# A change to a kernel

A Trainium2 kernel in raw Bass. Each change is traced through the code before it is run; then its result is given, and at the end why.

## The inputs

From the reference program:

~~~python
D_MODEL = 1024
BATCH = 1
SEQ = 512
DEPTH = 2
N_A_LAYERS = DEPTH // 2
N_B_LAYERS = DEPTH - N_A_LAYERS
SSM_GROUP = 16
SSM_GROUPS = D_MODEL // SSM_GROUP
SSM_STATE = 64
SSM_CHUNK = 128
DT_MIN = 1e-3
DT_MAX = 1e-1
HEAD_DIM = 64
N_HEADS = D_MODEL // HEAD_DIM
N_KV_HEADS = N_HEADS // 4
GQA_GROUP = N_HEADS // N_KV_HEADS
WINDOW = 128
ATTN_BLOCK = 128
ROPE_THETA = 500000.0
ROT_DIM = HEAD_DIM // 4
D_FF = 4 * D_MODEL
PLE_DIM = 256
RMS_EPS = 1e-6
NEG_INF = -1e30
RET_HEADS = 8
RET_DK = 64
RET_DV = 128
RET_CHUNK = 128
CONV_W = 1024
CONV_K = 3
MLA_HEADS = 8
MLA_NOPE = 128
MLA_ROPE = 64
MLA_DV = 128
Q_LORA = 384
KV_LORA = 256
ROPE_BASE = 10000.0
EPS = 1e-6
N_EVEN = (DEPTH + 1) // 2
N_ODD = DEPTH // 2
RET_QK = RET_HEADS * RET_DK
RET_V = RET_HEADS * RET_DV
EVEN_SPLITS = (RET_QK, RET_QK, RET_V, RET_V, CONV_W, CONV_W, CONV_W, CONV_W)
EVEN_IN = sum(EVEN_SPLITS)
EVEN_MIX = RET_V + CONV_W
MLA_QK = MLA_NOPE + MLA_ROPE
MLA_V = MLA_HEADS * MLA_DV
def setup_inputs(seed=0):
    out = dict(first_inputs(seed))
    for name, value in second_inputs(seed + 1).items():
        if name != "x":
            out[name + "_2"] = value
    return out
def setup_inputs(seed=0):
    import zlib
    import numpy as np
    out = dict(_drawn_inputs(seed))
    spreads = {}
    factors = {'norm_mix': 3.442,
     'ssm_lambda_re': 8.0,
     'kv_norm': 5.161,
     'attn_sinks': 3.323,
     'norm_ple': 8.0,
     'post_norm_2': 2.852,
     'even_conv_b_2': 8.0,
     'ret_gn_2': 5.016,
     'q_a_norm_2': 8.0,
     'kv_a_norm_2': 4.708}
    for name, (base, spread) in spreads.items():
        noise = np.random.default_rng([zlib.crc32(name.encode()), seed]).standard_normal(out[name].shape)
        drawn = base * np.exp(spread * noise) if base else spread * noise
        out[name] = __import__('jax').numpy.asarray(drawn.astype(out[name].dtype))
    for name, factor in factors.items():
        out[name] = (out[name] * factor).astype(out[name].dtype)
    return out
~~~

## The kernel

This version passes the check below. Parts that the changes do not touch are left out, as marked.

~~~python
from contextlib import ExitStack
import numpy as np
import concourse.bass as bass
from concourse import mybir
F32 = mybir.dt.float32
FR = mybir.dt.float32r
I32 = mybir.dt.int32
ALU = mybir.AluOpType
ACT = mybir.ActivationFunctionType
AX_X = mybir.AxisListType.X
P = 128
TOK = 512
D = 1024
KT = D // P
# ... lines 15 to 17 left out
EPS = 1e-6
NEG = -1e30
GR, GH, NST = 64, 16, 64
ST = P // GH
NC = TOK // ST
# ... lines 23 to 27 left out
HD, NKV, GQA, WIN = 64, 4, 4, 128
# ... lines 29 to 32 left out
RING = 4
# ... lines 34 to 45 left out
S0, SEG0, OUT0, NSTR, SEGS = {}, {}, {}, {}, {}
_s = _g = _o = 0
for _name, _n, _k in PHASES:
    S0[_name], SEG0[_name], OUT0[_name], NSTR[_name], SEGS[_name] = _s, _g, _o, _n, _k
# ... lines 50 to 52 left out
XT = {}
# ... lines 54 to 57 left out
    XT[_name] = _x
# ... lines 59 to 79 left out
class Chain:
# ... lines 81 to 84 left out
    def link(self, ins):
        ins.then_inc(self.sem, 1)
        self.n += 1
        self.eng.wait_ge(self.sem, self.now())
    def each(self, i, per):
        self.at, self.first = (i, per), self.n
# ... lines 91 to 93 left out
def program(nc, a):
    with ExitStack() as top:
# ... lines 96 to 99 left out
        ps = top.enter_context(nc.psum_tensor("ps", [P, 8, 512], F32))
        NRM, SX, SY, SZ = 4, 5, 6, 7
# ... lines 102 to 141 left out
        with ExitStack() as p0:
            X = {"P": tuple(area(p0, "P" + part, [P, 2, TOK], FR) for part in "hl")}
# ... lines 144 to 148 left out
        sq = area(main, "sq", [P, TOK])
        acc = area(main, "acc", [P, TOK])
        std = area(main, "std", [P, TOK])
        rstd = area(main, "rstd", [P, TOK])
        cols = area(main, "cols", [P, 64])
# ... lines 154 to 156 left out
        with ExitStack() as st:
# ... lines 158 to 170 left out
            with ExitStack() as st2:
# ... lines 172 to 174 left out
                sgr = area(st2, "sgr", [P, KT, TOK])
                cu = area(st2, "cu", [P, TOK + 2])
                cy = area(st2, "cy", [P, TOK])
# ... lines 178 to 201 left out
        lo_ready = sem("lo_ready")
        seg_done = sem("seg_done")
        evac = sem("evac")
        x_hi = sem("x_hi")
        x_lo = sem("x_lo")
        to_act = sem("to_act")
        to_dve = sem("to_dve")
        ssq_ready = sem("ssq_ready")
        sq_used = sem("sq_used")
        sq_made = sem("sq_made")
        nrm_ps = sem("nrm_ps")
        nrm_std = sem("nrm_std")
# ... lines 214 to 233 left out
        rk_ps, rs_ps, rk_sb, rs_sb, rkv_ps, rpv, r_ps, r_out = (
            sem(n) for n in ("rk_ps", "rs_ps", "rk_sb", "rs_sb", "rkv_ps", "rpv", "r_ps", "r_out"))
        def C(name):
            return cst[:, CC[name]]
        def gain(name, m):
            return gp[:, GC[name].start + m:GC[name].start + m + 1]
        eps = C("eps")
# ... lines 241 to 243 left out
        MSCALE = float(MN + MR) ** -0.5
        LAT_K = {"qb": 3, "kvb": 2}
        p_raw = tab[:, M8 - 16:M8, :].rearrange("p (k a) c -> p k (a c)", k=2)
        squares = (sq, cy)
# ... lines 248 to 267 left out
            for t in lags:
                eng.dma_start(T[GH * (ST - 1 - t):P, half, GH * t:GH * (t + 1), :], kst[0:GH * (t + 1), half, :, :]).then_inc(toep[half], 16)
        def out_place(sl):
            return (G if sl // 2 % 2 == 0 else E)[:, sl % 2, :, :]
        def output_matrices(eng, ch, sl, scratch):
            gs = slice(sl * SG, (sl + 1) * SG)
            return matrices(eng, ch, out_place(sl).rearrange("p g n -> p (g n)"), scratch, pwr, pwi, 1, by_group(bC[:, 0, :]), by_group(bC[:, 1, :]), gs, ALU.subtract)
# ... lines 275 to 281 stand in the diff
        def _(sp):
            sp.dma_start(lam[:, :, :], a["lam"]).then_inc(in_lam, 16)
            sp.dma_start(cst[:, :], a["cst"]).then_inc(in_cst, 16)
            sp.dma_start(gp[:, :], a["gp"]).then_inc(in_cst, 16)
            sp.dma_start(bB[:, :, :], a["bc"][:, 0:2, :]).then_inc(in_bc, 16)
            sp.dma_start(u[:, :, :], a["xch"]).then_inc(in_x, 16)
            sp.dma_start(gch[:, :], a["gch"]).then_inc(in_d, 16)
# ... lines 289 to 311 left out
            def next_strip(i, r):
                sp.wait_ge(lo_ready, RING * i + (r - RING + 1))
# ... lines 314 to 318 left out
            sp.wait_ge(seg_done, SEG0["glu"])
# ... lines 320 to 330 left out
        def _(pool):
            nc.gpsimd.memset(T[:, :, :, :], 0.0).then_inc(t_zero, 1)
            def low_strip(i, r):
                pool.wait_ge(hi_ready, RING * i + r + 1)
                for part in range(4):
                    cc = slice(part * D // 4, (part + 1) * D // 4)
                    last = nc.gpsimd.tensor_tensor(wlo[:, r, cc], raw[:, r, cc], whi[:, r, cc].bitcast(F32), ALU.subtract)
                last.then_inc(lo_ready, 1)
            low_strip(0, 0)
            for k in range(2):
                pool.wait_ge(x_hi, XT["p0"] + k + 1)
                nc.gpsimd.tensor_tensor(X["P"][1][:, k, :], p_raw[:, k, :], X["P"][0][:, k, :].bitcast(F32), ALU.subtract).then_inc(x_lo, 1)
# ... lines 343 to 348 left out
        def _(act):
            ch = Chain(act, act_ch)
            got = [0]
            nrm = [0]
            xs = [0]
            def split_strip(t, seg, slot=None, turn=None):
                if slot is None:
                    slot, turn = t % RING, t // RING + 1
                act.wait_ge(raw_in[slot], 16 * turn)
                if not isinstance(seg, int) or seg > 0:
                    act.wait_ge(seg_done, seg)
                nc.scalar.activation(whi[:, slot, :], raw[:, slot, :], ACT.Copy).then_inc(hi_ready, 1)
            def ahead(name, l):
                t = S0[name] + l + LEAD
                if t < NS:
                    split_strip(t, SEG0[name] + SEGS[name] * l)
            def ahead_loop(name, i, j):
                t = S0[name] + j + LEAD
                split_strip(None, SEG0[name] + SEGS[name] * j + SEGS[name] * RING * i, t % RING, t // RING + 1 + i)
            def answer(ins):
                ins.then_inc(to_dve, 1)
            def asked():
                got[0] += 1
                act.wait_ge(to_act, got[0])
            def high(dst, m, src, scale=None):
                if scale is None:
                    nc.scalar.activation(X[dst][0][:, m, :], src, ACT.Copy).then_inc(x_hi, 1)
# ... lines 376 to 385 stand in the diff
            act.wait_ge(in_cst, 32)
            nc.scalar.activation(tab[:, 5, :], tab[:, 1, :], ACT.Exp)
            nc.scalar.activation(tab[:, 6, :], tab[:, 4, :], ACT.Sin)
            ch.link(nc.scalar.activation(tab[:, 7, :], tab[:, 4, :], ACT.Abs))
            nc.scalar.activation(tab[:, 8, :], tab[:, 7, :], ACT.Sin, bias=C("halfpi"), scale=-1.0).then_inc(tabs, 1)
            act.wait_ge(in_x, 16)
            nc.scalar.activation(S[:, :, :], u[:, :, :], ACT.Square).then_inc(sq_x, 1)
            act.wait_ge(sq_x, 1)
            act.wait_ge(in_d, 48)
            for g in range(GR):
                last = nc.scalar.activation(u[:, g, :], u[:, g, :], ACT.Copy, scale=gch[:, g:g + 1])
            last.then_inc(u_gain, 1)
            def rotations(q):
                gs = slice(q * GQ, (q + 1) * GQ)
                act.wait_ge(turns, q + 1)
                nc.scalar.activation(Wsn[:, gs, :], Wc[:, gs, :], ACT.Sin, scale=C("turn"))
                ch.link(nc.scalar.activation(Wc[:, gs, :], Wc[:, gs, :], ACT.Abs))
                nc.scalar.activation(Wc[:, gs, :], Wc[:, gs, :], ACT.Sin, bias=C("halfpi"), scale=-2 * PI_IN).then_inc(w_ready, 1)
# ... lines 404 to 406 left out
            nc.scalar.activation(ssum[:, 1, :], ssum[:, 0, :], ACT.Sqrt, bias=eps, scale=1.0 / D).then_inc(std_x, 1)
            for sl in range(NSL):
# ... lines 409 to 420 left out
                nc.scalar.copy(vsb[:, :], ps[:, SX, :]).then_inc(v_sb, 1)
# ... lines 422 to 438 left out
            def feature_highs(pair):
                act.wait_ge(yt_ps, pair + 1)
                nc.scalar.activation(X["B"][0][:, 2 * pair:2 * pair + 2, :].rearrange("p m (c t) -> p m c t", t=ST), features, ACT.Copy).then_inc(x_hi, 2)
# ... lines 442 to 456 left out
            ahead("proj0", 0)
            ahead("proj0", 1)
            feature_highs(3)
            asked()
            ch.link(nc.scalar.activation(rcos[:, :], rsin[:, :], ACT.Abs))
            nc.scalar.activation(rsin[:, :], rsin[:, :], ACT.Sin)
            answer(nc.scalar.activation(rcos[:, :], rcos[:, :], ACT.Sin, bias=C("halfpi"), scale=-1.0))
            for m in range(KT):
                ahead("glu", 2 * m)
                ahead("glu", 2 * m + 1)
                o = OUT0["glu"] + 2 * m
                act.wait_ge(seg_done, SEG0["glu"] + 2 * m + 1)
                answer(nc.scalar.activation(sg[:, :], ps[:, o % RING, :], ACT.Sigmoid))
                asked()
                high("A", m, h[:, m, :], gain("mlp0", m))
                answer(nc.scalar.activation(sq[:, :], h[:, m, :], ACT.Square))
            def mlp(layer):
                root(D)
                for kind, c in (("up", 0), ("up", 1), ("down", 0), ("up", 2), ("down", 1), ("up", 3), ("down", 2), ("down", 3)):
                    name = f"{kind}{layer}_{c}"
                    if kind == "up":
                        dst = X[HIDDEN[layer][c % 2]][0]
                        with act.Fori(0, 8 // RING) as i:
                            for j in range(RING):
                                ahead_loop(name, i, j)
                                act.wait_ge(evac, OUT0[name] + RING * i + j + 1)
# ... lines 483 to 489 left out
                    else:
                        for m in range(KT):
                            ahead(name, m)
                            act.wait_ge(evac, OUT0[name] + m + 1)
                            high("B", m, h[:, m, :], gain(f"ple{layer}", m))
                            answer(nc.scalar.activation(sq[:, :], h[:, m, :], ACT.Square))
            def gate(layer):
                ahead(f"gate{layer}", 0)
                root(D)
                for m in range(KT):
                    act.wait_ge(evac, OUT0[f"gate{layer}"] + m + 1)
# ... lines 501 to 506 stand in the diff
                        high("C", m, h[:, m, :], gain("mix1", m))
                    else:
                        high("C", m, h[:, m, :], finpre[:, m:m + 1])
                        nc.scalar.activation(cy[:, :], h[:, m, :], ACT.Square, scale=gain("fin", m))
                    answer(nc.scalar.activation(sq[:, :], h[:, m, :], ACT.Square))
            mlp(0)
            gate(0)
            act.wait_ge(seg_done, SEG0["kv"])
            act.wait_ge(x_lo, XT["kvq"] + 16)
# ... lines 516 to 522 stand in the diff
            for j in range(2):
                act.wait_ge(vt_ps, j + 1)
                nc.scalar.copy(v1[:, :, j * P:(j + 1) * P], ps[:, NRM, :].rearrange("p (n d) -> p n d", n=NB)).then_inc(vt_done, 1)
            act.dma_start(sq[:, :], a["p"][1, :, 0, :]).then_inc(in_p, 16)
            act.dma_start(acc[:, :], a["p"][1, :, 1, :]).then_inc(in_p, 16)
            def exp1(un):
                b, q0 = un // 2 % 2, 16 * (un % SLOTS)
                sink = gain("sink", un // 4 * 2 + b)
                asked()
                for n in range(2):
                    nc.scalar.activation(sm1[:, un % SLOTS, n, :], sm1[:, un % SLOTS, n, :], ACT.Exp, bias=cols[:, q0 + 4 + n:q0 + 5 + n],
                                         scale=float(HD) ** -0.5, accum_out=cols[:, q0 + 6 + n:q0 + 7 + n])
                answer(nc.scalar.activation(cols[:, q0 + 8:q0 + 10], cols[:, q0 + 4:q0 + 6], ACT.Exp, bias=sink))
            exp1(0)
            exp1(1)
            for un in range(U1):
# ... lines 539 to 542 left out
                if un % 4 == 1 and un > 4:
                    m = un // 4 - 1
                    act.wait_ge(o_ps, m + 1)
                    high("A", m, ps[:, SX + m % 2, :])
                if un % 4 == 2 and un // 4 + 2 < NSTR["q"]:
                    ahead("q", un // 4 + 2)
            act.wait_ge(o_ps, KT)
            high("A", KT - 1, ps[:, SX + (KT - 1) % 2, :])
            act.wait_ge(in_p, 48)
            for k in range(2):
                high("C", k, (sq, acc)[k][:, :])
            for m in range(KT):
                ahead("wo", m)
                act.wait_ge(evac, OUT0["wo"] + m + 1)
                high("B", m, h[:, m, :], gain("mlp1", m))
                answer(nc.scalar.activation(sq[:, :], h[:, m, :], ACT.Square))
            for l in range(2):
                ahead("proj1", l)
# ... lines 561 to 572 stand in the diff
                act.wait_ge(vt_ps, n + 1)
                nc.scalar.copy(dst[:, :, m * P:(m + 1) * P], ps[:, bank, :].rearrange("p (n d) -> p n d", n=NB)).then_inc(vt_done, 1)
            for m in range(8):
                ahead("even", 8 + m)
                if m:
                    value(2 + m - 1, v2, m - 1)
            value(2 + 7, v2, 7)
            for m in range(8):
                ahead("even", 16 + m)
                act.wait_ge(evac, E0 + 16 + m + 1)
                nc.scalar.activation(sgr[:, m, :], ev[:, m % 2, :], ACT.Silu).then_inc(silu_done, 1)
            def head_squares(hh):
                act.wait_ge(r_ps, hh + 1)
                nc.scalar.activation(sq[:, :], ps[:, (SZ, SY)[hh % 2], :], ACT.Square).then_inc(ssq_ready, 1)
            for t in range(8):
                jp = t // 2
                ahead("even", 24 + 4 * t)
                if t % 2:
                    head_squares(2 * jp)
                ahead("even", 24 + 4 * t + 1)
                if t % 2:
                    root(P)
                    head_squares(2 * jp + 1)
                ahead("even", 24 + 4 * t + 2)
                asked()
                answer(nc.scalar.activation(cy[:, :], cu[:, 0:TOK], ACT.Identity, bias=gain("cb", t), scale=gain("cw", t)))
                if t % 2:
                    act.wait_ge(r_out, 2 * jp + 1)
                    root(P)
                ahead("even", 24 + 4 * t + 3)
                act.wait_ge(evac, E0 + 24 + 4 * t + 4)
                answer(nc.scalar.activation(sg[:, :], ev[:, 0, :], ACT.Silu))
                asked()
                high("A", t, cy[:, :])
            act.wait_ge(seg_done, SEG0["eout"])
            for hh in range(RH):
                act.wait_ge(r_out, hh + 1)
                high("C", hh, sgr[:, hh, :])
            def post(name):
                for m in range(KT):
                    for l in ((2 * m, 2 * m + 1) if name == "eout" else (m,)):
                        ahead(name, l)
                    act.wait_ge(evac, OUT0[name] + m + 1)
                    answer(nc.scalar.activation(sq[:, :], (ybuf if name == "eout" else ybuf3)[:, m, :], ACT.Square))
# ... lines 617 to 622 stand in the diff
                if m >= 2:
                    act.wait_ge(sq_used, m - 1)
# ... lines 625 to 631 stand in the diff
                high("L", m, kn[:, m, :], gain("qa", m) if m < 3 else gain("kva", m - 3))
                answer(nc.scalar.activation(sq[:, :], kn[:, m, :], ACT.Square))
                if m == 2:
                    root(QL)
            for l in range(NSTR["qb"]):
                ahead("qb", l)
            root(KL)
            for l in range(NSTR["kvb"]):
                ahead("kvb", l)
            for m in range(8):
                value(10 + m, v3, m, (SZ, NRM)[m % 2])
            def exp3(un):
                n, q0 = (un % NB + 1) * P, 8 * (un % SLOTS)
                asked()
                answer(nc.scalar.activation(sm3[:, un % SLOTS, 0:n], sm3[:, un % SLOTS, 0:n], ACT.Exp, bias=cols[:, q0 + 1:q0 + 2],
                                            scale=MSCALE, accum_out=cols[:, q0 + 2:q0 + 3]))
            def gates(m):
                act.wait_ge(evac, OUT0["mgate"] + m + 1)
# ... lines 650 to 652 left out
            for un in range(U3):
# ... lines 654 to 660 left out
                if un % NB == 1 and un > NB:
                    act.wait_ge(o_out, un // NB)
                    high("C", un // NB - 1, sg[:, :])
                if un % NB == 2:
                    ahead("mgate", un // NB)
            gates(MH - 1)
            act.wait_ge(o_out, MH)
            high("C", MH - 1, sg[:, :])
            post("oout")
            assert xs[0] == XT["oo"] + 8
        @block.tensor
        def _(pe):
            nrm = [0]
            def product(slot, k, bank, xh, xl, first, last):
                w = slice(k * P, (k + 1) * P)
                out = ps[:, bank, :]
                nc.tensor.matmul(out, whi[:, slot, w], xh, start=first, stop=False)
                nc.tensor.matmul(out, whi[:, slot, w], xl, start=False, stop=False)
                return nc.tensor.matmul(out, wlo[:, slot, w], xh, start=False, stop=last)
            def short_strip(name, l, per, k_tiles, x, xt, x0=0, banks=None):
                slot = (S0[name] + l) % RING
                pe.wait_ge(lo_ready, S0[name] + l + 1)
                for q in range(per):
                    o = OUT0[name] + per * l + q
                    bank = o % RING if banks is None else banks[q]
                    if o >= RING:
                        pe.wait_ge(evac, o - RING + 1)
                    for k in range(k_tiles):
                        pe.wait_ge(x_lo, xt + x0 + k + 1)
                        last = product(slot, q * k_tiles + k, bank, X[x][0][:, x0 + k, :], X[x][1][:, x0 + k, :], k == 0, k == k_tiles - 1)
                    last.then_inc(seg_done, 1)
# ... lines 692 to 707 left out
            for sl in range(NSL):
# ... lines 709 to 718 left out
                for g in range(SG):
                    last = nc.tensor.matmul(ps[:, SX, g * NC:(g + 1) * NC], ET[:, g, :], u[:, sl * SG + g, :], start=True, stop=True)
# ... lines 721 to 742 left out
            def features_of(pair):
                pe.wait_ge(yg_ready, 2 * pair + 2)
                if pair:
                    pe.wait_ge(x_lo, XT["y"] + 2 * pair)
                for t in range(ST):
                    last = nc.tensor.transpose(ps[:, SY + t // 4, t % 4 * P:(t % 4 + 1) * P], yt[:, pair % 2, t, :, :].rearrange("p g h -> p (g h)"), C("ident"))
# ... lines 749 to 757 left out
            short_strip("proj0", 0, 4, 2, "P", XT["p0"], banks=(0, 1, NRM, SX))
            features_of(3)
            def strip(name, l, j, x, xt, step=1, each=None):
                slot, bank = (S0[name] + j) % RING, (OUT0[name] + j) % RING
                pe.wait_ge(lo_ready, S0[name] + l + 1)
                pe.wait_ge(evac, OUT0[name] + l - RING + 1)
                for k in range(KT):
                    if j == 0:
                        pe.wait_ge(x_lo, xt + step * k + 1)
                    last = product(slot, k, bank, X[x][0][:, k, :], X[x][1][:, k, :], k == 0, k == KT - 1)
# ... lines 768 to 773 stand in the diff
                    pe.wait_ge(lo_ready, S0[name] + l + 1)
                    pe.wait_ge(evac, OUT0[name] + l)
                for k in (2 * part, 2 * part + 1):
                    last = product(slot, k, NRM, X[x][0][:, k, :], X[x][1][:, k, :], k == 0, k == KT - 1)
                if part == 3:
                    last.then_inc(seg_done, 1)
            def add_squares(k):
                pe.wait_ge(sq_made, k + 1)
                last = nc.tensor.matmul(ps[:, NRM, :], C("ones"), squares[k % 2][:, :], start=(k == 0), stop=(k == KT - 1))
                last.then_inc(sq_used if k < KT - 1 else nrm_ps, 1)
            def strips(name, x, xt, step=1, n=8, between=None):
                if between is None:
                    with pe.Fori(0, n // RING) as i:
                        for j in range(RING):
                            strip(name, RING * i + j, j, x, xt, step)
                else:
                    for l in range(n):
                        strip(name, l, l, x, xt, step)
                        if l == 0:
                            between()
            def norm(src=None, bank=NRM):
                nrm[0] += 1
                pe.wait_ge(ssq_ready, nrm[0])
                nc.tensor.matmul(ps[:, bank, :], C("ones"), acc[:, :] if src is None else src, start=True, stop=True).then_inc(nrm_ps, 1)
            def mlp(layer):
                for kind, c in (("up", 0), ("up", 1), ("down", 0), ("up", 2), ("down", 1), ("up", 3), ("down", 2), ("down", 3)):
                    if kind == "up":
                        strips(f"up{layer}_{c}", MLP_IN[layer], XT[f"mlp{layer}"], between=None if c else norm)
                    else:
                        strips(f"down{layer}_{c}", HIDDEN[layer][c % 2], XT[f"hid{layer}_{c}"])
                strips(f"gate{layer}", "B", XT[f"gate{layer}"], between=norm)
            def partners(n, perm, src, bank):
                nc.tensor.matmul(ps[:, bank, :], C(perm), src, start=True, stop=True).then_inc(rope_ps, 1)
            def transposes(src, bank, n=NB):
                for k in range(n):
                    last = nc.tensor.transpose(ps[:, bank, k * P:(k + 1) * P], src[:, k * P:(k + 1) * P], C("ident"))
                return last
# ... lines 811 to 817 stand in the diff
            partners(1, "perm1", kv1[:, 1, :], SY)
            for j in range(2):
                if j:
                    pe.wait_ge(vt_done, j)
                transposes(kv1[:, 2 + j, :], NRM).then_inc(vt_ps, 1)
            partners(2, "perm1", q1[:, 0, :], SZ)
            pe.wait_ge(vt_done, 2)
            for part in range(4):
                strip_part("q", 1, part, "C")
# ... lines 827 to 836 left out
            def values1(un):
# ... lines 838 to 842 left out
                if un % 4 == 0 and m >= 2:
                    pe.wait_ge(x_lo, XT["o"] + m - 1)
                for k in range(2):
                    n = un % 2 * 2 + k
                    for kb in range(2):
# ... lines 848 to 850 left out
                        last = nc.tensor.matmul(ps[r, SX + m % 2, n * P:(n + 1) * P], v, pt1[:, un % 2, (2 * k + kb) * P:(2 * k + kb + 1) * P],
# ... lines 852 to 856 left out
            for un in range(U1):
                m = un // 4
                if m + 2 < KT:
                    strip_part("q", m + 2, un % 4, "C")
                if un % 4 == 0 and m + 1 < KT:
                    pe.wait_ge(rope_done, 3 + m)
                    pe.wait_ge(evac, OUT0["q"] + m + 2)
# ... lines 864 to 869 left out
                for k in range(4):
                    last = nc.tensor.transpose(ps[:, 2 + un % 2, k * P:(k + 1) * P], sm1[:, un % SLOTS, k // 2, k % 2 * P:(k % 2 + 1) * P], C("ident"))
                last.then_inc(pt_ps, 1)
                if un:
                    values1(un - 1)
            values1(U1 - 1)
            strips("wo", "A", XT["o"])
            for l in range(2):
                short_strip("proj1", l, 4, 2, "C", XT["p1"])
# ... lines 879 to 889 stand in the diff
                    pe.wait_ge(rope_done, 10 + m - 1)
                partners(10 + m, "perm2", (q2 if m < 4 else k2)[:, m % 4, :], SX + m % 2)
                if m:
                    pe.wait_ge(evac, OUT0["even"] + 8 + m)
                    if m > 1:
                        pe.wait_ge(vt_done, 2 + m - 1)
                    transposes(ev[:, (m - 1) % 2, :], SZ).then_inc(vt_ps, 1)
            pe.wait_ge(evac, OUT0["even"] + 16)
            pe.wait_ge(vt_done, 2 + 7)
            transposes(ev[:, 1, :], SZ).then_inc(vt_ps, 1)
            with pe.Fori(0, 8 // RING) as i:
                for j in range(RING):
                    strip("even", 16 + RING * i + j, 16 + j, "C", XT["even"])
            pe.wait_ge(rope_done, 18)
            pe.wait_ge(vt_done, 10)
            def ret_scores(jp):
# ... lines 906 to 908 left out
                transposes(k2[:, jp, :], SX).then_inc(rk_ps, 1)
# ... lines 910 to 915 left out
            def ret_keys_values(jp):
                pe.wait_ge(rk_sb, jp + 1)
                for n in range(NB - 1):
                    for b in range(2):
                        hh = 2 * jp + b
                        last = nc.tensor.matmul(ps[64 * b:64 * b + 64, SX, n * P:(n + 1) * P], k2[:, jp, n * P + 64 * b:n * P + 64 * b + 64],
                                                v2[:, n, hh * P:(hh + 1) * P], start=True, stop=True)
                last.then_inc(rkv_ps, 1)
            def ret_out(jp, b):
# ... lines 925 to 927 left out
                for n in range(NB):
                    cc = slice(n * P, (n + 1) * P)
                    last = nc.tensor.matmul(ps[:, (SZ, SY)[b], cc], v2[:, n, hh * P:(hh + 1) * P], ev[:, 1, cc], start=True, stop=(n == 0))
                    if n:
                        last = nc.tensor.matmul(ps[:, (SZ, SY)[b], cc], acc[r, cc], q2[r, jp, cc], start=False, stop=True)
                last.then_inc(r_ps, 1)
            for l in range(32):
                even(24 + l)
# ... lines 936 to 942 left out
                elif l % 8 == 4:
                    norm(sq[:, :])
                    ret_out(jp, 1)
                elif l % 8 == 5:
                    norm(sq[:, :])
            with pe.Fori(0, 2) as i:
                for j in range(8):
                    slot, bank = (S0["eout"] + j) % RING, (OUT0["eout"] + j // 2) % RING
                    pe.wait_ge(lo_ready, S0["eout"] + j + 1 + 8 * i)
                    if j % 2 == 0:
                        pe.wait_ge(evac, OUT0["eout"] + j // 2 - RING + 1 + 4 * i)
                    x, xt = ("A", XT["conv"]) if j % 2 == 0 else ("C", XT["ret"])
                    for k in range(KT):
                        if j < 2:
                            pe.wait_ge(x_lo, xt + k + 1)
# ... lines 958 to 970 stand in the diff
            for l in range(NSTR["kvb"]):
                short_strip("kvb", l, 4, 2, "L", XT["lat"], 3)
                pe.wait_ge(evac, OUT0["kvb"])
                if l >= 2:
                    pe.wait_ge(rope_done, 18 + l)
                partners(19 + l, "perm2", qr[:, l, :], SX + l % 2)
            for m in range(8):
                pe.wait_ge(evac, OUT0["kvb"] + 8 + m + 1)
# ... lines 979 to 982 left out
                transposes(sm3[:, m % SLOTS, :], (SZ, NRM)[m % 2]).then_inc(vt_ps, 1)
            pe.wait_ge(evac, OUT0["mgate"])
# ... lines 985 to 992 left out
            def values3(un):
# ... lines 994 to 997 left out
                for kb in range(n + 1):
                    last = nc.tensor.matmul(ps[:, SX + hh % 2, n * P:(n + 1) * P], v3[:, kb, hh * P:(hh + 1) * P], ev[:, un % 2, kb * P:(kb + 1) * P],
# ... lines 1000 to 1005 left out
            for un in range(U3):
                strip_part("mgate", un // 4, un % 4, "A")
# ... lines 1008 to 1016 left out
            strips("oout", "C", XT["oo"])
            norm()
        @block.vector
        def _(dve):
            ch = Chain(dve, dve_ch)
            V = nc.vector
            asks, given, nrm = [0], [0], [0]
            xs = [XT["y"]]
# ... lines 1025 to 1093 left out
            V.tensor_scalar(bC[:, 0, :], bC[:, 0, :], C("sgn"), None, ALU.mult).then_inc(c_ready, 1)
            def gc(x):
                return x.rearrange("p (g c) -> p g c", g=SG)
            def scan(sl):
# ... lines 1098 to 1105 left out
                V.tensor_tensor_scan(z2[:, :], dec[:, :, :].rearrange("p g c -> p (g c)"), z1[:, :], 0.0, ALU.mult, ALU.add).then_inc(z_ready, 1)
# ... lines 1107 to 1114 left out
            def inputs(sl):
# ... lines 1116 to 1121 left out
                matrices(V, ch, E[:, sl % 2, :, :].rearrange("p g n -> p (g n)"), bt[:, :], pEr, sEi, 0, b1, b2, gs, ALU.add).then_inc(e_ready, 1)
# ... lines 1123 to 1132 left out
            V.tensor_reduce(ssum[:, 0, :], ps[:, NRM, :].rearrange("p (g c) -> p c g", c=NC), AX_X, ALU.add).then_inc(ss_x, 1)
# ... lines 1134 to 1142 left out
            for sl in range(NSL):
                if sl in (NSL // 2, NSL - 1):
                    b = int(sl == NSL - 1)
                    dve.wait_ge(k_out, b + 1)
                    V.tensor_tensor(kst[0:GH, b, :, :], kst[0:GH, b, :, :], skip[:, b, :, :], ALU.add).then_inc(kst_ready, 1)
# ... lines 1148 to 1153 left out
            def ask(ins):
                ins.then_inc(to_act, 1)
                asks[0] += 1
# ... lines 1157 to 1159 left out
            def out_ready(name, o, ends=1):
                dve.wait_ge(seg_done, SEG0[name] + ends * (o + 1))
            def bank(name, o):
                return ps[:, (OUT0[name] + o) % RING, :]
            def low(dst, m, src, g=None):
# ... lines 1165 to 1167 left out
                if g is None:
                    V.tensor_tensor(lo, src, hi, ALU.subtract).then_inc(x_lo, 1)
                else:
                    V.scalar_tensor_tensor(lo, src, g, hi, ALU.mult, ALU.subtract).then_inc(x_lo, 1)
            adds = [0]
            def start_sum():
                V.memset(acc[:, :], 0.0).then_inc(acc_add, 1)
                adds[0] += 1
            def add_square(last):
                dve.wait_ge(acc_add, adds[0])
                V.tensor_tensor(acc[:, :], acc[:, :], sq[:, :], ALU.add).then_inc(ssq_ready if last else acc_add, 1)
                adds[0] += not last
            def root(dst=rstd):
                nrm[0] += 1
                dve.wait_ge(nrm_std, nrm[0])
                ch.link(V.reciprocal(dst[:, :], std[:, :]))
            def scaled(name, o, dst, ends=1, at=None, by=None):
                out_ready(name, o, ends)
                V.tensor_tensor(dst, bank(name, o) if at is None else ps[:, at, :], (rstd if by is None else by)[:, :], ALU.mult).then_inc(evac, 1)
            def rotate(n, src, dst, part_bank, cos, sin, s1, s2):
# ... lines 1188 to 1190 left out
                V.tensor_tensor(dst, s1, s2, ALU.add).then_inc(rope_done, 1)
            def feature_lows(pair):
                xs[0] += 2
                dve.wait_ge(x_hi, xs[0])
                for m in (2 * pair, 2 * pair + 1):
                    V.tensor_tensor(by_token(X["B"][1][:, m, :]), features[:, m % 2, :, :], by_token(X["B"][0][:, m, :].bitcast(F32)), ALU.subtract).then_inc(x_lo, 1)
            for sl in range(2, 6):
                outputs(sl)
            dve.wait_ge(x_lo, XT["p0"] + 2)
# ... lines 1200 to 1205 left out
            for m in range(4):
                out_ready("proj0", m)
                V.tensor_copy(ple[:, m, :], ps[:, (0, 1, NRM, SX)[m], :]).then_inc(evac, 1)
            feature_lows(3)
            for m in range(4, KT):
                out_ready("proj0", m)
                V.tensor_copy(ple[:, m, :], bank("proj0", m)).then_inc(evac, 1)
            dve.wait_ge(in_pos, 16)
            ch.link(V.tensor_copy(rsin[:, :], rcos[:, :].bitcast(I32)))
            ch.link(V.tensor_scalar(rsin[:, :], rsin[:, :], C("inv"), None, ALU.mult))
            reduce_angle(rsin[:, :], rcos[:, :])
            ask(V.tensor_scalar(rsin[:, :], rsin[:, :], -PI_IN, PI_IN, ALU.max, ALU.min))
            answered()
            start_sum()
            for m in range(KT + 1):
                if m == 0:
                    dve.wait_ge(in_h, 32)
                if m:
                    low("A", m - 1, h[:, m - 1, :], gain("mlp0", m - 1))
                    answered()
                    add_square(m == KT)
                if m < KT:
                    answered()
                    out_ready("glu", 2 * m + 1)
                    V.tensor_tensor(ev[:, 0, :], bank("glu", 2 * m + 1), sg[:, :], ALU.mult).then_inc(evac, 2)
                if m < KT:
                    dve.wait_ge(evac, OUT0["glu"] + 2 * m + 2)
                    ask(V.tensor_tensor(h[:, m, :], h[:, m, :], ev[:, 0, :], ALU.add))
                    dve.wait_ge(to_act, asks[0])
            def mlp(layer):
                root()
                for kind, c in (("up", 0), ("up", 1), ("down", 0), ("up", 2), ("down", 1), ("up", 3), ("down", 2), ("down", 3)):
                    name = f"{kind}{layer}_{c}"
                    if kind == "up":
                        x = X[HIDDEN[layer][c % 2]]
                        with dve.Fori(0, 8 // RING) as i:
                            for j in range(RING):
                                o = RING * i + j
                                dve.wait_ge(seg_done, SEG0[name] + o + 1)
                                V.scalar_tensor_tensor(ev[:, 0, :], bank(name, j), 0.0, rstd[:, :], ALU.max, ALU.mult).then_inc(evac, 1)
                                dve.wait_ge(x_hi, xs[0] + o + 1)
                                V.tensor_tensor(x[1][:, o, :], sg[:, :], x[0][:, o, :].bitcast(F32), ALU.subtract).then_inc(x_lo, 1)
                        xs[0] += 8
                    elif c < CHUNKS - 1:
                        with dve.Fori(0, 8 // RING) as i:
                            for j in range(RING):
                                o = RING * i + j
                                dve.wait_ge(seg_done, SEG0[name] + o + 1)
                                V.tensor_tensor(h[:, o, :], bank(name, j), h[:, o, :], ALU.add).then_inc(evac, 1)
                    else:
                        dve.wait_ge(evac, OUT0[name])
                        start_sum()
                        for m in range(KT):
                            out_ready(name, m)
                            V.tensor_tensor(h[:, m, :], bank(name, m), h[:, m, :], ALU.add).then_inc(evac, 1)
                            dve.wait_ge(evac, OUT0[name] + m + 1)
                            low("B", m, h[:, m, :], gain(f"ple{layer}", m))
                            answered()
                            add_square(m == KT - 1)
# ... lines 1265 to 1270 stand in the diff
                if layer == 1:
                    ch.link(V.memset(acc2, 0.0))
                def finish(m):
                    if layer == 0:
                        low("A", m, h[:, m, :], gain("kvn", m))
                        low("C", m, h[:, m, :], gain("mix1", m))
                        answered()
                        add_square(m == KT - 1)
                    else:
# ... lines 1280 to 1290 stand in the diff
                    if m:
                        finish(m - 1)
                    if m < KT:
                        answered()
                        ch.link(V.tensor_tensor(ev[:, 1, :], sg[:, :], ple[:, m, :], ALU.mult))
                        ask(V.tensor_tensor(h[:, m, :], h[:, m, :], ev[:, 1, :], ALU.add))
                        dve.wait_ge(to_act, asks[0])
            mlp(0)
            gate(0)
            root()
            dve.wait_ge(seg_done, SEG0["kv"])
            V.memset(k1[:, :, 0:P], 0.0)
            for o in range(4):
                scaled("kv", o, kv1[:, o, :])
            scaled("q", 0, q1[:, 0, :])
            dve.wait_ge(evac, OUT0["q"] + 1)
            dve.wait_ge(in_a1, 32)
            rc, rs = rope1[:, 0, :], rope1[:, 1, :]
            for j in range(2):
                rotate(j, kv1[:, j, :], k1[:, j, P:], ps[:, SX + j, :], rc, rs, ev[:, 0, :], ev[:, 1, :])
# ... lines 1311 to 1313 left out
            def masked_max(un):
                q0 = 16 * (un % SLOTS)
                mx, mm, ng = cols[:, q0:q0 + 2], cols[:, q0 + 2:q0 + 4], cols[:, q0 + 4:q0 + 6]
                msk = msk1[:, 0:2, :] if un % 2 == 0 else msk1[:, 1:3, :]
                dve.wait_ge(sc_ps, un + 1)
                V.tensor_tensor(sm1[:, un % SLOTS, :, :], ps[:, un % 2, :].rearrange("p (n k) -> p n k", n=2), msk, ALU.add).then_inc(sc_out, 1)
# ... lines 1320 to 1322 left out
                ask(V.tensor_scalar(ng, mm, -1.0, None, ALU.mult))
            def normed(un):
                q0 = 16 * (un % SLOTS)
                rsum, es, dn, rc_ = (cols[:, q0 + k:q0 + k + 2] for k in (6, 8, 10, 12))
                answered()
                ch.link(V.tensor_tensor(dn, rsum, es, ALU.add))
                ch.link(V.reciprocal(rc_, dn))
# ... lines 1330 to 1332 left out
            scaled("q", 1, q1[:, 1, :], at=NRM)
            masked_max(0)
            masked_max(1)
            for un in range(U1):
# ... lines 1337 to 1344 left out
                if un % 4 == 2 and un > 4:
                    low("A", un // 4 - 1, ps[:, SX + (un // 4 - 1) % 2, :])
                if un % 4 == 3 and un // 4 + 2 < KT:
                    scaled("q", un // 4 + 2, q1[:, un // 4 + 2, :], at=NRM)
            low("A", KT - 1, ps[:, SX + (KT - 1) % 2, :])
            dve.wait_ge(in_p, 48)
            for k in range(2):
                low("C", k, (sq, acc)[k][:, :])
            dve.wait_ge(x_lo, xs[0])
            start_sum()
            for m in range(KT):
                out_ready("wo", m)
                V.tensor_tensor(h[:, m, :], bank("wo", m), h[:, m, :], ALU.add).then_inc(evac, 1)
                dve.wait_ge(evac, OUT0["wo"] + m + 1)
                low("B", m, h[:, m, :], gain("mlp1", m))
                answered()
                add_square(m == KT - 1)
            for o in range(8):
                out_ready("proj1", o)
                V.tensor_copy(ple[:, o, :], bank("proj1", o)).then_inc(evac, 1)
            mlp(1)
# ... lines 1366 to 1380 stand in the diff
            V.memset(cu[:, 0:2], 0.0)
            for m in range(8):
                if m >= 2:
                    dve.wait_ge(vt_ps, 2 + m - 1)
                scaled("even", 8 + m, ev[:, m % 2, :])
                qk = (q2 if m < 4 else k2)[:, m % 4, :]
                if m == 0:
                    dve.wait_ge(evac, OUT0["even"] + 8)
                rotate(10 + m, qk, qk, ps[:, SX + m % 2, :], rcos[:, :], rsin[:, :], acc[:, :], cy[:, :])
                dve.wait_ge(rope_done, 10 + m + 1)
            for m in range(8):
# ... lines 1392 to 1395 left out
                scaled("even", 16 + m, ev[:, m % 2, :])
            dve.wait_ge(silu_done, 8)
            E0 = OUT0["even"]
# ... lines 1399 to 1406 left out
            def decayed(jp):
                dve.wait_ge(rk_ps, jp + 1)
                dve.wait_ge(rs_ps, 2 * jp + 2)
                for b in range(2):
                    cc = slice(64 * b, 64 * b + 64)
                    last = V.tensor_scalar(by_chunk(k2[:, jp, :])[:, :, cc], by_chunk(ps[:, SX, :])[:, :, cc],
# ... lines 1413 to 1416 left out
            def states(jp):
                dve.wait_ge(rkv_ps, jp + 1)
                ch.link(V.tensor_copy(acc[:, P:2 * P], ps[:, SX, 0:P]))
                gam = cst[:, CC["gam"].start + jp:CC["gam"].start + jp + 1]
                for n in range(2, NB):
                    last = V.scalar_tensor_tensor(acc[:, n * P:(n + 1) * P], acc[:, (n - 1) * P:n * P], gam,
                                                  ps[:, SX, (n - 1) * P:n * P], ALU.mult, ALU.add)
# ... lines 1424 to 1426 left out
            def head_out(jp, b):
                hh = 2 * jp + b
                nrm[0] += 1
                dve.wait_ge(nrm_std, nrm[0])
                ch.link(V.reciprocal(std[:, :], std[:, :]))
                ch.link(V.tensor_tensor(std[:, :], ps[:, (SZ, SY)[b], :], std[:, :], ALU.mult))
                V.scalar_tensor_tensor(sgr[:, hh, :], std[:, :], gain("gn", hh), sgr[:, hh, :], ALU.mult, ALU.mult).then_inc(r_out, 1)
            for k in range(8):
                o, jp = 24 + 4 * k, k // 2
                scaled("even", o, cu[:, 2:])
                scaled("even", o + 1, ev[:, 0, :])
                dve.wait_ge(evac, E0 + o + 2)
# ... lines 1439 to 1463 left out
            def post(name, buf, g, ends):
                start_sum()
                for m in range(KT):
                    out_ready(name, m, ends)
                    V.tensor_copy(buf[:, m, :], bank(name, m)).then_inc(evac, 1)
# ... lines 1469 to 1490 left out
            for m in range(5):
# ... lines 1492 to 1504 left out
                if m == 2:
                    dve.wait_ge(nrm_ps, nrm[0] + 1)
# ... lines 1507 to 1512 left out
            dve.wait_ge(x_lo, xs[0])
# ... lines 1514 to 1524 left out
            dve.wait_ge(evac, OUT0["mgate"])
            dve.wait_ge(vt_ps, 18)
            dve.wait_ge(in_cm, 16)
            def masked_max3(un):
                n, q0 = (un % NB + 1) * P, 8 * (un % SLOTS)
                dve.wait_ge(sc_ps, U1 + un + 1)
                V.tensor_tensor(sm3[:, un % SLOTS, 0:n], ps[:, un % 2, 0:n], cm[:, TOK - n:TOK], ALU.add).then_inc(sc_out, 1)
# ... lines 1532 to 1534 left out
            def normed3(un):
# ... lines 1536 to 1538 left out
                V.tensor_scalar(sm3[:, un % SLOTS, 0:n], sm3[:, un % SLOTS, 0:n], cols[:, q0 + 3:q0 + 4], None, ALU.mult).then_inc(p_ready, 1)
            def gated(hh):
                dve.wait_ge(o_ps, KT + hh + 1)
                dve.wait_ge(silu_done, 8 + hh + 1)
                V.tensor_tensor(sg[:, :], ps[:, SX + hh % 2, :], sg3[:, hh, :], ALU.mult).then_inc(o_out, 1)
# ... lines 1544 to 1612 left out
def layouts(v):
# ... lines 1614 to 1641 left out
    def cols(x):
# ... lines 1643 to 1649 left out
    xt = x.reshape(NC, ST, GR, GH)[:, ::-1]
# ... lines 1651 to 1676 left out
~~~

## The check

Each version is built for the chip and then run in the instruction-level simulator with its race detector on. The run must end, and the outputs must be finite and agree with the reference within bounds. A version can fail by a data race, a semaphore race, a deadlock, NaN or inf, wrong values, a read of memory that it has not written, or a refusal by the build. The simulator fills memory that was never written with NaN and refuses most reads of bytes that still belong to an earlier tile.

## Change 1, to the kernel above

~~~diff
--- before.py
+++ after.py
@@ -275,7 +275,7 @@
         features = ps[:, SY:SZ + 1, :].rearrange("p b (t s c) -> p s c (b t)", t=ST // 2, s=2)
         def by_token(x):
             return x.rearrange("p (c t) -> p c t", t=ST)
-        finpre = cols[:, 0:KT]
+        finpre, eps2 = cols[:, 0:KT], cols[:, KT:KT + 1]
         acc2 = cu[:, 2:]
         block = top.enter_context(nc.Block())
         @block.sync
@@ -376,10 +376,10 @@
                 else:
                     nc.scalar.activation(X[dst][0][:, m, :], src, ACT.Copy, scale=scale).then_inc(x_hi, 1)
                 xs[0] += 1
-            def root(n):
+            def root(n, bias=eps):
                 nrm[0] += 1
                 act.wait_ge(nrm_ps, nrm[0])
-                nc.scalar.activation(std[:, :], ps[:, NRM, :], ACT.Sqrt, bias=eps, scale=1.0 / n).then_inc(nrm_std, 1)
+                nc.scalar.activation(std[:, :], ps[:, NRM, :], ACT.Sqrt, bias=bias, scale=1.0 / n).then_inc(nrm_std, 1)
             act.wait_ge(in_lam, 16)
             nc.scalar.activation(tab[:, 0, :], lam[:, 2, :], ACT.Exp).then_inc(tabs, 1)
             act.wait_ge(ang, 1)
@@ -501,6 +501,8 @@
                     answer(nc.scalar.activation(sg[:, :], ev[:, 0, :], ACT.Sigmoid))
                     if m + 1 < KT:
                         ahead(f"gate{layer}", m + 1)
+                    else:
+                        ahead(("kv", "even")[layer], 0)
                     asked()
                     if layer == 0:
                         high("A", m, h[:, m, :], gain("kvn", m))
@@ -516,7 +518,7 @@
             act.dma_start(rope1[:, :, :], a["rope1"]).then_inc(in_a1, 16)
             act.dma_start(msk1[:, :, :], a["msk1"]).then_inc(in_a1, 16)
             root(D)
-            for l in range(NSTR["kv"]):
+            for l in range(1, NSTR["kv"]):
                 ahead("kv", l)
             for l in range(2):
                 ahead("q", l)
@@ -561,12 +563,11 @@
             mlp(1)
             gate(1)
             E0 = OUT0["even"]
-            for l in range(2):
-                ahead("even", l)
-            root(D)
+            ahead("even", 1)
+            root(D, eps2)
             nrm[0] += 1
-            asked()
-            nc.scalar.activation(std[:, :], sq[:, :], ACT.Sqrt, bias=eps, scale=1.0 / D).then_inc(nrm_std, 1)
+            act.wait_ge(nrm_ps, nrm[0])
+            nc.scalar.activation(sq[:, :], ps[:, SX, :], ACT.Sqrt, bias=eps, scale=1.0 / D).then_inc(nrm_std, 1)
             for l in range(2, 8):
                 ahead("even", l)
             def value(n, dst, m, bank=SZ):
@@ -617,6 +618,7 @@
                 root(D)
             post("eout")
             act.dma_start(cm[:, :], a["cm"]).then_inc(in_cm, 16)
+            ahead("odd", 0)
             for m in range(KT):
                 asked()
                 high("A", m, h[:, m, :], gain("pre1", m))
@@ -625,7 +627,6 @@
                 nc.scalar.activation(squares[m % 2][:, :], h[:, m, :], ACT.Square).then_inc(sq_made, 1)
             root(D)
             O0 = OUT0["odd"]
-            ahead("odd", 0)
             for m in range(5):
                 ahead("odd", 1 + m)
                 act.wait_ge(evac, O0 + 1 + m + 1)
@@ -768,6 +769,17 @@
                     if each is not None:
                         each(k)
                 last.then_inc(seg_done, 1)
+            def first_strips(name, n, x, xt, step=1, each=None):
+                pe.wait_ge(lo_ready, S0[name] + n)
+                pe.wait_ge(evac, OUT0[name] + n - RING)
+                for k in range(KT):
+                    pe.wait_ge(x_lo, xt + step * k + 1)
+                    for l in range(n):
+                        last = product((S0[name] + l) % RING, k, (OUT0[name] + l) % RING, X[x][0][:, k, :], X[x][1][:, k, :], k == 0, k == KT - 1)
+                        if k == KT - 1:
+                            last.then_inc(seg_done, 1)
+                    if each is not None:
+                        each(k)
             def strip_part(name, l, part, x):
                 slot = (S0[name] + l) % RING
                 if part == 0:
@@ -811,7 +823,9 @@
             short_strip("proj0", 1, 4, 2, "P", XT["p0"])
             strips("glu", "B", XT["y"], n=16)
             mlp(0)
-            strips("kv", "A", XT["kvq"], 2, n=NSTR["kv"], between=norm)
+            first_strips("kv", 3, "A", XT["kvq"], 2)
+            norm()
+            strip("kv", 3, 3, "A", XT["kvq"], 2)
             strip("q", 0, 0, "C", XT["kvq"] + 1, 2)
             pe.wait_ge(evac, OUT0["q"] + 1)
             partners(0, "perm1", kv1[:, 0, :], SX)
@@ -879,11 +893,12 @@
             mlp(1)
             def even(l):
                 strip("even", l, l, "C", XT["even"])
-            for l in range(8):
+            first_strips("even", 3, "C", XT["even"])
+            nrm[0] += 1
+            norm(acc2)
+            nc.tensor.matmul(ps[:, SX, :], C("ones"), acc[:, :], start=True, stop=True).then_inc(nrm_ps, 1)
+            for l in range(3, 8):
                 even(l)
-                if l == 1:
-                    norm()
-                    norm(acc2, SX)
             for m in range(8):
                 even(8 + m)
                 if m >= 2:
@@ -958,13 +973,13 @@
                         last = product(slot, k, bank, X[x][0][:, k, :], X[x][1][:, k, :], j % 2 == 0 and k == 0, j % 2 == 1 and k == KT - 1)
                     last.then_inc(seg_done, 1)
             norm()
-            for l in range(NSTR["odd"]):
-                strip("odd", l, l, "A", XT["odd"], each=None if l else add_squares)
-                if l == 1:
+            first_strips("odd", 2, "A", XT["odd"], each=add_squares)
+            for l in range(2, NSTR["odd"]):
+                strip("odd", l, l, "A", XT["odd"])
+                if l == 2:
                     pe.wait_ge(evac, OUT0["odd"] + 1)
                     partners(18, "perm2", kr, SX)
-                if l == 4:
-                    norm()
+            norm()
             for l in range(NSTR["qb"]):
                 short_strip("qb", l, 2, 3, "L", XT["lat"])
             norm()
@@ -1265,6 +1280,7 @@
             def gate(layer):
                 name = f"gate{layer}"
                 if layer == 1:
+                    V.memset(eps2, EPS * EPS)
                     ch.link(V.tensor_tensor(finpre, gp[:, GC["fin"]], gp[:, GC["pre0"]], ALU.mult))
                 root()
                 start_sum()
@@ -1280,11 +1296,9 @@
                         low("C", m, h[:, m, :], finpre[:, m:m + 1])
                         answered()
                         add_square(m == KT - 1)
-                        last = V.tensor_tensor(acc2, acc2, cy[:, :], ALU.add)
-                        if m < KT - 1:
-                            ch.link(last)
-                        else:
-                            last.then_inc(ssq_ready, 1)
+                        ch.link(V.tensor_tensor(acc2, acc2, cy[:, :], ALU.add))
+                        if m == KT - 1:
+                            V.scalar_tensor_tensor(acc2, acc[:, :], EPS, acc2, ALU.mult, ALU.add).then_inc(ssq_ready, 1)
                 for m in range(KT + 1):
                     if m < KT:
                         scaled(name, m, ev[:, 0, :])
@@ -1366,15 +1380,11 @@
             gate(1)
             root()
             nrm[0] += 1
-            dve.wait_ge(nrm_ps, nrm[0])
-            ch.link(V.tensor_tensor(sq[:, :], ps[:, SX, :], rstd[:, :], ALU.mult))
-            V.tensor_copy(sgr[:, KT - 1, :], rstd[:, :])
-            ask(V.tensor_tensor(sq[:, :], sq[:, :], rstd[:, :], ALU.mult))
-            dve.wait_ge(nrm_std, nrm[0])
-            ch.link(V.reciprocal(sq[:, :], std[:, :]))
-            ch.link(V.tensor_tensor(rstd[:, :], rstd[:, :], sq[:, :], ALU.mult))
             for o in range(8):
                 scaled("even", o, (q2 if o < 4 else k2)[:, o % 4, :])
+                if o == 3:
+                    dve.wait_ge(nrm_std, nrm[0])
+                    ch.link(V.reciprocal(sgr[:, KT - 1, :], sq[:, :]))
             for m in range(KT):
                 last = V.scalar_tensor_tensor(h[:, m, :], h[:, m, :], gain("fin", m), sgr[:, KT - 1, :], ALU.mult, ALU.mult)
             ch.link(last)
~~~

### Trace

1. Hunks in order.
- Setup: `eps2` becomes column 8 of `cols`, beside `finpre` (columns 0 to 7).
- ACT `root` gains `bias`.
- ACT `gate`: at m = 7 it issues `ahead("kv", 0)` or `ahead("even", 0)`.
- ACT kv: the loop starts at 1.
- ACT even: only `ahead("even", 1)` remains, then `root(D, eps2)`, then a Sqrt from bank SX into `sq`. An `asked()` goes.
- ACT odd: `ahead("odd", 0)` moves above the high/square loop.
- PE: new `first_strips`, k outermost over n banks and n ring slots.
- PE kv: three strips, `norm()`, strip 3.
- PE even: three strips, `norm(acc2)` into NRM, ones times `acc` into SX.
- PE odd: two strips with `add_squares`, `partners(18)` after strip 2, `norm()` after the last strip.
- DVE `gate`: memset of `eps2`; a final `scalar_tensor_tensor` folds `acc` into `acc2`.
- DVE even: the old second-norm chain is replaced by a reciprocal of `sq` into `sgr[:, 7, :]` after o = 3.

2. Is the algebra the same? Before: r1 = 1/sqrt(H/D + e), r2 = 1/sqrt(r1²·F/D + e), with H the sum of h² and F the sum of (h·fin)². The product r1·r2 is 1/sqrt(F/D + e·(H/D + e)) = 1/sqrt((F + e·H)/D + e²). The new `acc2` holds F + EPS·H per partition, and `eps2` is `EPS * EPS`, about 1e-12, a normal fp32. `rstd` is thus the old product, and `sgr[:, 7, :]` is 1/sqrt(H/D + e), the old `rstd` copy. The values agree up to rounding.

3. `eps2`: who writes it before ACT reads it? `V.memset(eps2, EPS * EPS)` runs on DVE ahead of `ch.link(...finpre...)`, whose increment comes from a later DVE instruction. ACT reads it after `nrm_ps`, which needs `ssq_ready` from the end of the gate. Column 8 earlier held `es` of slot 0; DVE consumed that in `normed` before `wo`, and ACT's write was covered by `answered()`. Later `masked_max3` may reuse column 8, but DVE has passed `nrm_std` by then. The [P,1] bias pointer and the memset into SBUF are legal operands.

4. End of `gate(1)`. `add_square(True)` writes `acc` and raises `ssq_ready`. Then `ch.link(acc2 += cy)` waits for its own completion. Then `acc2 = acc*EPS + acc2` raises `ssq_ready` again. Could the read of `acc` be stale? The Trainium skill's page on the Vector engine warns of a same-engine read after write without a semaphore, and names one intervening DVE op or the semaphore as removing it. Here a whole DVE add lies between, and its completion is waited on, so the in-order `acc` write has landed. `acc2` itself is closed by the link.

5. PE counters for even. `nrm[0] += 1` then `norm(acc2)` adds another, so the wait is on both `ssq_ready` increments; `acc` and `acc2` are final. `nrm_ps` rises once for NRM and once for SX, as before. ACT: `root` takes the first count, then `nrm[0] += 1` and the wait take the second. DVE: `root()` takes the first `nrm_std`, and o = 3 the second. The removed `ask` on DVE pairs with the removed `asked()` on ACT, so `to_act` stays level.

6. Bank SX is now read by ACT, and `partners(10, ..., SX)` overwrites it. DVE no longer reads SX here, so what holds PE back? `even(8)` waits `evac >= OUT0 + 8 - 4 + 1`, that is OUT0+5, so `scaled` o = 4 is complete. DVE issues o = 4 only after `dve.wait_ge(nrm_std, nrm[0])` at o = 3, which ACT's SX read raised. `partners(10)` follows `even(8)` on PE. The order holds.

7. `sq` is written by ACT while DVE may still read it from `add_square`? The `acc` update for m = 7 raises `ssq_ready`, PE answers with `nrm_ps`, and ACT waits for that. The next writer of `sq` is `head_squares`, behind `r_ps`, long after the reciprocal. `acc` is overwritten by `rotate(10)`, after `nrm_std` covered the SX matmul. `std` is read by the reciprocal in `root` and no longer rewritten.

8. `first_strips` indices. n = 3: `evac >= OUT0 - 1`; l = 2 reuses the bank of output OUT0-2, so the previous tenant is evacuated. n = 2: `evac >= OUT0 - 2`; l = 1 reuses output OUT0-3, likewise. `lo_ready >= S0 + n` covers strips 0 to n-1. Each group has its own bank, with `start` only at k = 0, so no zero region is shared. `seg_done` rises in strip order at k = 7. kv's last wait is XT+15, the eighth A entry when A and C alternate, and strip 3 needs no later one.

9. Can the grouped strips starve? LEAD is in an omitted line. `ahead` at l guarantees earlier strips below l are consumed, and slot reuse with RING = 4 permits at most 3. If LEAD is 3, `ahead("gate1", 7)` already supplies even strip 2. If 2, `ahead("even", 0)`, now inside the gate, supplies it; that wait is `seg_done >= SEG0["even"]`, already met since ACT saw all eight gate evacuations. `ahead("even", 1)` wants strip 0 finished, and PE needs only gate highs and lows for that. kv is the same: strip 3 comes either from `ahead("kv", 0)` or from `ahead("kv", 1)` after `root`, and PE runs `norm()` before strip 3, so `root` is released.

10. Odd. The first two strips are supplied by the last `eout` aheads for either LEAD; the moved `ahead("odd", 0)` supplies strip 2 or 3 and its `seg_done` wait is met by finished `eout` segments. Per k: x_lo, four of the six products' slots aside, then `add_squares(k)`.

11. Step 10 misstates the count: per k there are two strips of three matmuls, six in all, then one square matmul. ACT's `sq_used` wait at m is m-1, met by `add_squares(m-2)`, which needs earlier squares, highs and lows. No cycle.

12. `norm()` after strip 5: DVE at m = 2 waits `nrm_ps`. Strip 5 needs `evac >= OUT0+2`, reached with m = 0 (output 1). It also needs `lo_ready >= S0+6`, from `ahead("odd", 2)` or `ahead("odd", 3)`; the latter is issued at ACT m = 2 ahead of `root(QL)`. `partners(18)` after strip 2 needs output 0 only, and strip 2 needs `evac >= OUT0-1`, so a rotation waiting on it cannot block PE.

13. The forecast is a pass. The riskiest new access is ACT's read of SX against `partners(10)`, closed by the `nrm_std` wait at o = 3 together with the `evac` wait in `strip` for `even(8)`. The remaining doubt is the omitted DVE lines around odd and the omitted LEAD.

Verdict before the run: it passes the check (chance of passing: 87 in 100).

### Result

The version passed the check. It also gave the right result on a Trainium2 chip.

## Why change 1 passed

A near version failed with a data race:

~~~text
RaceCondition: Single-core race (core 0)
READ(sq) without proper synchronization with prior op WRITE(sq) which is Activation instruction #793, but this READ is only synchronized with Activation instructions through #788.
Prior Instruction I-2166 : ACT Activation wait:S[r_ps]>=1 out=[dt.float32@sq_set:[[512, 128], [1, 512]]] in=[dt.float32@ps_set+3584:[[4096, 128], [1, 512]], 0, 1, 0] func=ActivationFunctionType.Square  update:S[ssq_ready]++1
[cut]
~~~

From that version to this one:

~~~diff
--- before.py
+++ after.py
@@ -897,5 +897,4 @@
             nrm[0] += 1
             norm(acc2)
-            nrm[0] -= 1
             nc.tensor.matmul(ps[:, SX, :], C("ones"), acc[:, :], start=True, stop=True).then_inc(nrm_ps, 1)
             for l in range(3, 8):
~~~

One thing this change could break is PE's running count of `ssq_ready`. With B the count before the end of `gate(1)`, DVE raises it twice: once in `add_square(m == KT - 1)` and once on the final `scalar_tensor_tensor` into `acc2`. PE now makes only one `norm` call there, so `nrm[0] += 1` before `norm(acc2)` supplies the other step. That norm waits for B+2, both increments, and the next one waits for B+3, the first `head_squares`. The old code reached the same total with two `norm` calls.

The near version differs by one line, `nrm[0] -= 1`, after `norm(acc2)`. Its next norm therefore waits for B+2, already met. The message names the unordered write: the Square on ACT that waits `r_ps` >= 1, reads `ps` at element 3584 = 7 × 512, bank SZ, and raises `ssq_ready`. That is `head_squares(0)` writing `sq`. The reader is cut off; it is likely PE's first `norm(sq[:, :])`. The deciding rule comes from the code, that each increment must be counted by the waiter; the message confirms it. This version also gave the right result on the chip.

The trace in hindsight. Step 5 decided the touched count: `norm(acc2)` waits for both `ssq_ready` increments. It did not carry that count on to the later `norm(sq[:, :])` calls, where the near version broke, and step 13 put the main risk on bank SX instead. Step 10's "four of the six products' slots aside" is false: all six matmuls per k are issued, two strips of three, then one square matmul, as step 11 says. The other recounted values hold, including OUT0+5 for `even(8)`, XT+15 for kv and OUT0+2 for odd strip 5. Step 9 and parts of steps 10 and 12 rested on the left-out LEAD; the pass settles that doubt for the value used.

To carry over. When two waits on a counted semaphore are merged into one while the producer still increments twice, add up both sides and follow the count to the next wait on that semaphore, where a shortfall lets a read run before its write.
